# Attention trunk: who evacuates the transposed probabilities and which semaphore counts it, with attention and HGRN step schedules reordered

A Trainium2 kernel in raw Bass, reviewed for correctness before it was run.

## The reference

~~~python
import jax, jax.numpy as jnp
from jax import lax
import numpy as np
D_MODEL = 1024
BATCH = 1
SEQ = 256
DEPTH = 4
N_MIXERS = 3
SWA_HEADS = 16
SWA_KV_HEADS = 4
SWA_HEAD_DIM = 64
SWA_WINDOW = 128
SWA_QKV_DIM = (SWA_HEADS + 2 * SWA_KV_HEADS) * SWA_HEAD_DIM
HGRN_HEADS = 8
HGRN_EXPAND = 128
HGRN_HEAD_DIM = D_MODEL // HGRN_HEADS
HGRN_CHUNK = 64
HGRN_IN_DIM = 2 * HGRN_HEADS * HGRN_EXPAND + 2 * HGRN_HEADS * HGRN_HEAD_DIM
FOX_HEADS = 16
FOX_HEAD_DIM = 64
FOX_BLOCK = 128
FOX_IN_DIM = 3 * FOX_HEADS * FOX_HEAD_DIM + FOX_HEADS
FOX_FORGET_BIAS_INIT = 2.0
D_FF = 4 * D_MODEL
EPS = 1e-6
N_A = (DEPTH + 2) // 3
N_B = (DEPTH + 1) // 3
N_C = DEPTH // 3
kernel_name = "hybrid_swa_hgrn2_fox_trunk"
def rms_norm(x, g):
    xf = x.astype(jnp.float32)
    y = xf * lax.rsqrt(jnp.mean(xf * xf, axis=-1, keepdims=True) + EPS)
    return (y * g.astype(jnp.float32)).astype(x.dtype)
def swa_sink_attention(h, w_qkv, b_qkv, sinks, w_o):
    B, T, _ = h.shape
    W, KV, dh = SWA_WINDOW, SWA_KV_HEADS, SWA_HEAD_DIM
    G = SWA_HEADS // KV
    nb = T // W
    qkv = h @ w_qkv + b_qkv
    q, k, v = jnp.split(qkv, [SWA_HEADS * dh, (SWA_HEADS + KV) * dh], axis=-1)
    q = q.reshape(B, nb, W, KV, G, dh) * (dh ** -0.5)
    k = k.reshape(B, nb, W, KV, dh)
    v = v.reshape(B, nb, W, KV, dh)
    k_band = jnp.concatenate([jnp.pad(k[:, :-1], ((0, 0), (1, 0), (0, 0), (0, 0), (0, 0))), k], axis=2)
    v_band = jnp.concatenate([jnp.pad(v[:, :-1], ((0, 0), (1, 0), (0, 0), (0, 0), (0, 0))), v], axis=2)
    s = jnp.einsum('bnqhgd,bnkhd->bnhgqk', q, k_band).astype(jnp.float32)
    qi = jnp.arange(W)[:, None]
    kk = jnp.arange(2 * W)[None, :]
    rel = qi + W - kk
    in_window = (rel >= 0) & (rel < W)
    blk = jnp.arange(nb)[:, None, None]
    mask = in_window[None] & ((blk > 0) | (kk[None] >= W))
    s = jnp.where(mask[None, :, None, None], s, -jnp.inf)
    sink = sinks.astype(jnp.float32).reshape(KV, G)[None, None, :, :, None, None]
    sink = jnp.broadcast_to(sink, s.shape[:-1] + (1,))
    p = jax.nn.softmax(jnp.concatenate([s, sink], axis=-1), axis=-1)[..., :-1]
    o = jnp.einsum('bnhgqk,bnkhd->bnqhgd', p.astype(v.dtype), v_band)
    return o.reshape(B, T, SWA_HEADS * dh) @ w_o
def hgrn2_mixer(h, w_in, lb, g_norm, w_o):
    B, T, _ = h.shape
    H, K, V, C = HGRN_HEADS, HGRN_EXPAND, HGRN_HEAD_DIM, HGRN_CHUNK
    nc = T // C
    proj = h @ w_in
    q, f_logit, i_in, g = jnp.split(proj, [H * K, 2 * H * K, 2 * H * K + H * V], axis=-1)
    f = lb + (1.0 - lb) * jax.nn.sigmoid(f_logit.astype(jnp.float32))
    log_f = jnp.log(f)
    k = 1.0 - f
    def to_chunks(a, d):
        return a.astype(jnp.float32).reshape(B, nc, C, H, d).transpose(1, 0, 3, 2, 4)
    xs = (to_chunks(jax.nn.silu(q), K), to_chunks(k, K), to_chunks(i_in, V), to_chunks(log_f, K))
    causal = jnp.tril(jnp.ones((C, C), dtype=bool))[:, :, None]
    def step(S, inp):
        qc, kc, vc, gc = inp
        bcum = jnp.cumsum(gc, axis=2)
        diff = jnp.where(causal, bcum[:, :, :, None, :] - bcum[:, :, None, :, :], -jnp.inf)
        A = jnp.einsum('bhtk,bhsk,bhtsk->bhts', qc, kc, jnp.exp(diff))
        o = jnp.einsum('bhts,bhsv->bhtv', A, vc) + jnp.einsum('bhtk,bhkv->bhtv', qc * jnp.exp(bcum), S)
        b_last = bcum[:, :, -1]
        S_new = jnp.exp(b_last)[..., None] * S + jnp.einsum(
            'bhsk,bhsv->bhkv', kc * jnp.exp(b_last[:, :, None, :] - bcum), vc)
        return S_new, o
    S0 = jnp.zeros((B, H, K, V), jnp.float32)
    _, o = lax.scan(step, S0, xs)
    o = o.transpose(1, 0, 3, 2, 4).reshape(B, T, H, V)
    o = o * lax.rsqrt(jnp.mean(o * o, axis=-1, keepdims=True) + EPS)
    o = o.reshape(B, T, H * V) * g_norm.astype(jnp.float32) * jax.nn.silu(g.astype(jnp.float32))
    return o.astype(h.dtype) @ w_o
def fox_attention(h, w_in, b_in, w_o):
    B, T, _ = h.shape
    H, dh, Q = FOX_HEADS, FOX_HEAD_DIM, FOX_BLOCK
    nb = T // Q
    proj = h @ w_in + b_in
    q, k, v, f_logit = jnp.split(proj, [H * dh, 2 * H * dh, 3 * H * dh], axis=-1)
    log_f = jax.nn.log_sigmoid(f_logit.astype(jnp.float32))
    c = jnp.cumsum(log_f, axis=1).transpose(0, 2, 1)
    q = q.reshape(B, T, H, dh) * (dh ** -0.5)
    k = k.reshape(B, T, H, dh)
    v = v.reshape(B, T, H, dh)
    q_blocks = q.reshape(B, nb, Q, H, dh).transpose(1, 0, 2, 3, 4)
    c_blocks = c.reshape(B, H, nb, Q).transpose(2, 0, 1, 3)
    pos_blocks = jnp.arange(T).reshape(nb, Q)
    kpos = jnp.arange(T)
    def block(args):
        qb, cb, pb = args
        s = jnp.einsum('bqhd,bkhd->bhqk', qb, k).astype(jnp.float32)
        s = s + (cb[..., :, None] - c[..., None, :])
        s = jnp.where((pb[:, None] >= kpos[None, :])[None, None], s, -jnp.inf)
        p = jax.nn.softmax(s, axis=-1)
        return jnp.einsum('bhqk,bkhd->bqhd', p.astype(v.dtype), v)
    o = lax.map(block, (q_blocks, c_blocks, pos_blocks))
    o = o.transpose(1, 0, 2, 3, 4).reshape(B, T, H * dh)
    return o @ w_o
def setup_inputs(seed: int = 0) -> dict:
    key = jax.random.key(seed)
    ks = jax.random.split(key, 18)
    f32 = jnp.float32
    def nrm(k, shape, fan_in):
        return jax.random.normal(k, shape, f32) * (fan_in ** -0.5)
    def gain(k, shape):
        return 1.0 + 0.02 * jax.random.normal(k, shape, f32)
    fox_b_in = 0.02 * jax.random.normal(ks[16], (N_C, FOX_IN_DIM), f32)
    fox_b_in = fox_b_in.at[:, 3 * FOX_HEADS * FOX_HEAD_DIM:].add(FOX_FORGET_BIAS_INIT)
    return {
        "x": jax.random.normal(ks[0], (BATCH, SEQ, D_MODEL), f32),
        "norm_mix": gain(ks[1], (DEPTH, D_MODEL)),
        "norm_mlp": gain(ks[2], (DEPTH, D_MODEL)),
        "norm_final": gain(ks[3], (D_MODEL,)),
        "w_up": nrm(ks[4], (DEPTH, D_MODEL, D_FF), D_MODEL),
        "w_down": nrm(ks[5], (DEPTH, D_FF, D_MODEL), D_FF),
        "swa_w_qkv": nrm(ks[6], (N_A, D_MODEL, SWA_QKV_DIM), D_MODEL),
        "swa_b_qkv": 0.02 * jax.random.normal(ks[7], (N_A, SWA_QKV_DIM), f32),
        "swa_sinks": 0.5 * jax.random.normal(ks[8], (N_A, SWA_HEADS), f32),
        "swa_w_o": nrm(ks[9], (N_A, SWA_HEADS * SWA_HEAD_DIM, D_MODEL), SWA_HEADS * SWA_HEAD_DIM),
        "hgrn_w_in": nrm(ks[10], (N_B, D_MODEL, HGRN_IN_DIM), D_MODEL),
        "hgrn_lb_logits": 0.1 * jax.random.normal(ks[11], (DEPTH, HGRN_HEADS * HGRN_EXPAND), f32),
        "hgrn_g_norm": gain(ks[12], (N_B, HGRN_HEADS * HGRN_HEAD_DIM)),
        "hgrn_w_o": nrm(ks[13], (N_B, HGRN_HEADS * HGRN_HEAD_DIM, D_MODEL), HGRN_HEADS * HGRN_HEAD_DIM),
        "fox_w_in": nrm(ks[14], (N_C, D_MODEL, FOX_IN_DIM), D_MODEL),
        "fox_b_in": fox_b_in,
        "fox_w_o": nrm(ks[15], (N_C, FOX_HEADS * FOX_HEAD_DIM, D_MODEL), FOX_HEADS * FOX_HEAD_DIM),
    }
def reference(x, norm_mix, norm_mlp, norm_final, w_up, w_down,
              swa_w_qkv, swa_b_qkv, swa_sinks, swa_w_o,
              hgrn_w_in, hgrn_lb_logits, hgrn_g_norm, hgrn_w_o,
              fox_w_in, fox_b_in, fox_w_o):
    lb_soft = jax.nn.softmax(hgrn_lb_logits.astype(jnp.float32), axis=0)
    lower_bounds = jnp.cumsum(lb_soft, axis=0) - lb_soft[0]
    for i in range(DEPTH):
        h = rms_norm(x, norm_mix[i])
        m, j = i % N_MIXERS, i // N_MIXERS
        if m == 0:
            y = swa_sink_attention(h, swa_w_qkv[j], swa_b_qkv[j], swa_sinks[j], swa_w_o[j])
        elif m == 1:
            y = hgrn2_mixer(h, hgrn_w_in[j], lower_bounds[i], hgrn_g_norm[j], hgrn_w_o[j])
        else:
            y = fox_attention(h, fox_w_in[j], fox_b_in[j], fox_w_o[j])
        x = x + y
        h = rms_norm(x, norm_mlp[i])
        x = x + jnp.square(jax.nn.relu(h @ w_up[i])) @ w_down[i]
    return rms_norm(x, norm_final)
_drawn_inputs = setup_inputs
def setup_inputs(seed=0):
    import zlib
    import numpy as np
    out = dict(_drawn_inputs(seed))
    spreads = {}
    factors = {'norm_mix': 3.417,
     'norm_final': 3.018,
     'swa_sinks': 3.784,
     'hgrn_lb_logits': 8.0,
     'hgrn_g_norm': 7.35}
    for name, (base, spread) in spreads.items():
        noise = np.random.default_rng([zlib.crc32(name.encode()), seed]).standard_normal(out[name].shape)
        drawn = base * np.exp(spread * noise) if base else spread * noise
        out[name] = __import__('jax').numpy.asarray(drawn.astype(out[name].dtype))
    for name, factor in factors.items():
        out[name] = (out[name] * factor).astype(out[name].dtype)
    return out
~~~

## The kernel before

This version passed the check below.

Parts that the change does not touch are left out, as marked.

~~~python
import concourse.bass as bass
from concourse import mybir
from contextlib import ExitStack
F32 = mybir.dt.float32
F32R = mybir.dt.float32r
BF16 = mybir.dt.bfloat16
I16 = mybir.dt.int16
ALU = mybir.AluOpType
ACT = mybir.ActivationFunctionType
AX = mybir.AxisListType
P = 128
D = 1024
T = 256
DEPTH = 4
TT = T // P
KT = D // P
FF = 4 * D
EPS = 1e-6
HALF = 512
UNIT = 2048
RING = 4
RAWS = 2
PAIRS = FF // (2 * HALF)
MASKED = -1.0e30
HEADS = 16
KV_HEADS = 4
DH = 64
GROUP = 4
GROUPS = HEADS // GROUP
Q_SCALE = DH ** -0.5
HG_HEADS = 8
LEVELS = 8
MIXERS = ["swa", "hgrn", "fox"]
KIND = [MIXERS[i % 3] for i in range(DEPTH)]
MIX_UNITS = {"swa": 6, "hgrn": 16, "fox": 12}
OUT_UNITS = 4
MLP_UNITS = 8 * PAIRS
def unit_bases():
    at, mix, out, mlp = 0, [], [], []
    for kind in KIND:
        mix.append(at)
        out.append(at + MIX_UNITS[kind])
        mlp.append(at + MIX_UNITS[kind] + OUT_UNITS)
        at = mlp[-1] + MLP_UNITS
    return mix, out, mlp, at
MIX0, OUT0, MLP0, ALL_UNITS = unit_bases()
CHUNKS = {"swa": [2, 0, 1], "hgrn": [0, 2, 1, 3, 4, 5, 6, 7], "fox": [2, 0, 4, 3, 1, 5]}
def split(*units):
    return [s for n in units for s in (("round", n), ("rest", n))]
def after(n, first, second, third=None):
# ... lines 51 to 54 left out
STEPS = {
    "swa": (split(2, 3) + [("spread",), ("feat", "k", 0), ("feat", "k", 1), ("root",), ("tok", "v", 0, 0), ("tok", "v", 0, 1)]
            + after(4, [("feat", "q", 0)], [("feat", "q", 1)], [("feat", "q", 2), ("feat", "q", 3)])
            + [("feat", "q", 4), ("score", 0), ("max", 0), ("exp", 0), ("feat", "q", 5), ("scale", 0), ("feat", "q", 6)]
            + [("score", 1), ("max", 1), ("turn", 0), ("exp", 1), ("feat", "q", 7), ("scale", 1), ("value", 0)]
            + split(6) + [("round", 7), ("score", 2), ("turn", 1), ("max", 2), ("exp", 2), ("value", 1), ("scale", 2)]
            + [("outT", 0), ("score", 3), ("max", 3), ("turn", 2), ("exp", 3), ("rest", 7), ("value", 2), ("scale", 3)]
            + after(8, [("proj", 0, 0), ("turn", 3)], [("proj", 0, 1), ("value", 3)], [("proj", 0, 2), ("outT", 1)])
            + [("proj", 0, 3)] + projection(10)),
    "fox": (split(2, 3) + [("spread",), ("feat", "k", 0), ("feat", "k", 1), ("root",), ("gate",), ("feat", "k", 2), ("feat", "k", 3)]
            + after(4, [("feat", "q", 0)], [("feat", "q", 1)], [("feat", "q", 2), ("feat", "q", 3)])
            + split(6) + [("round", 7), ("tok", "v", 0, 0), ("rest", 7), ("score", 0), ("max", 0), ("exp", 0), ("tok", "v", 0, 1)]
            + [("scale", 0), ("round", 8), ("feat", "k", 4), ("rest", 8), ("turn", 0), ("round", 9), ("feat", "k", 5)]
            + [("rest", 9), ("score", 1), ("max", 1), ("exp", 1), ("value", 0), ("feat", "k", 6), ("feat", "k", 7), ("scale", 1)]
            + after(10, [("feat", "q", 4)], [("feat", "q", 5)], [("feat", "q", 6), ("feat", "q", 7)])
            + [("round", 12), ("tok", "v", 1, 0), ("rest", 12), ("score", 2), ("turn", 1), ("max", 2), ("exp", 2)]
            + [("round", 13), ("value", 1), ("rest", 13), ("scale", 2), ("score", 3), ("max", 3), ("exp", 3), ("tok", "v", 1, 1)]
            + [("scale", 3), ("turn", 2), ("outT", 0), ("value", 2)]
            + after(14, [("proj", 0, 0), ("turn", 3)], [("proj", 0, 1), ("value", 3)], [("proj", 0, 2), ("outT", 1)])
            + [("proj", 0, 3)] + projection(16)),
    "hgrn": (split(2, 3) + [("spread",), ("feat", "q", 0), ("feat", "q", 1), ("root",), ("feat", "q", 2), ("feat", "q", 3)]
             + after(4, [("feat", "f", 0)], [("feat", "f", 1)], [("feat", "f", 2), ("feat", "f", 3)])
             + [("feat", "q", 4), ("round", 6), ("feat", "q", 5), ("level", 0, 0), ("rest", 6), ("round", 7), ("feat", "q", 6)]
             + [("rest", 7), ("level", 0, 1), ("feat", "q", 7)]
             + after(8, [("feat", "f", 4), ("level", 0, 2)], [("feat", "f", 5)])
             + [("feat", "f", 6), ("level", 0, 3), ("feat", "f", 7)]
             + split(10, 11) + [("tok", "i", 0, 0), ("level", 0, 4), ("level", 1, 0), ("tok", "i", 0, 1), ("level", 0, 5), ("level", 1, 1)]
             + split(12, 13) + [("tok", "i", 1, 0), ("level", 0, 6), ("level", 1, 2), ("tok", "i", 1, 1), ("level", 0, 7), ("level", 1, 3)]
             + split(14, 15) + [("tok", "g", 0, 0), ("level", 1, 4), ("cross", 0), ("tok", "g", 0, 1), ("level", 1, 5), ("mix", 0, 0)]
             + split(16, 17) + [("mix", 0, 1), ("tok", "g", 1, 0), ("level", 1, 6), ("tok", "g", 1, 1), ("level", 1, 7)]
             + [("outT", 0), ("cross", 1), ("mix", 1, 0), ("mix", 1, 1)]
             + split(18) + [("proj", 0, 0)] + split(19) + [("proj", 0, 1), ("proj", 0, 2)]
             + [("outT", 1), ("proj", 0, 3)] + projection(20)),
}
TILE_BANKS = {("swa", "feat", "q", 6): 3, ("swa", "feat", "q", 7): 7, ("fox", "feat", "k", 4): 3, ("fox", "feat", "k", 5): 7,
              ("fox", "tok", "v", 1, 1): 3}
CHUNK_OF = {
    "swa": lambda s: 0 if s[1] in "kv" else 1 + s[2] // 4,
    "fox": lambda s: {"k": (0, 3), "q": (1, 4)}[s[1]][s[2] // 4] if s[0] == "feat" else (2, 5)[s[2]],
    "hgrn": lambda s: {"q": (0, 2), "f": (1, 3)}[s[1]][s[2] // 4] if s[0] == "feat" else {"i": 4, "g": 6}[s[1]] + s[2],
}
class Plan:
    def __init__(self):
        self.full, self.free, self.before = {}, {}, {}
        self.order = {}
        self.fills, self.last, self.counts, self.turn = [0] * 8, [None] * 8, {}, 0
        self.walk()
    def take(self, key, bank, signal, times=1, count=1):
        self.before[key] = self.last[bank]
        self.last[bank] = key
# ... lines 105 to 117 left out
    def work(self, key, signal):
        bank = TILE_BANKS.get((KIND[key[0]], *key[1:]))
        if bank is not None:
            self.take(key, bank, signal)
            return
        self.take(key, 4 + self.turn % 4, signal)
        self.turn += 1
    def walk(self):
        for c in range(2):
            self.take(("param", c), c, "cols_copied")
        for l, kind in enumerate(KIND):
            for b in range(4):
                self.take(("normT", 2 * l, b), 4 + b, "actT_lo")
            self.turn = 0
            for s in STEPS[kind]:
                if s[0] == "feat":
# ... lines 134 to 137 left out
                        self.note((l, *s), "sig_ready")
                if s[0] == "root":
                    self.work((l, *s), "spread_ready")
                if s[0] == "tok":
                    self.work((l, *s), "gate_ready" if s[1] == "g" else "v_ready")
                    if s[1] == "g":
                        self.note((l, *s), "sig_ready")
                if s[0] == "gate":
                    self.work((l, *s), "gate_rows_ready")
                    self.work((l, "gateT"), "gateT_ready")
                if s[0] == "score":
                    for b in range(3):
                        self.take((l, *s, b), b, "exp_ready")
                if s[0] == "turn":
                    for b in range(3):
                        self.take((l, *s, b), 4 + b, "turned_v" if b == 1 else "turned_a")
                if s[0] == "value":
                    self.take((l, *s, 0), 3, "o_ready_a")
                    self.take((l, *s, 1), 7, "o_ready_v")
                if s[0] == "level":
                    for t in range(TT):
                        self.take((l, *s, t), 2 * ((s[1] + s[2]) % 2) + t, "level_out")
                    self.note((l, *s), "level_q")
                    if s[2] > 0:
                        self.note((l, *s), "level_k")
                if s[0] == "cross":
                    self.take((l, *s), 0, "mixT_ready")
                if s[0] == "mix":
                    self.take((l, *s), 2 + s[2], "hg_scaled")
                if s[0] == "outT":
                    for b in (2 * s[1], 2 * s[1] + 1):
                        if kind == "hgrn":
                            self.take(("outT", l, b), 4 + b, "actT_lo")
                        else:
                            self.note(("outT", l, b), "actT_lo")
                if s[0] == "proj" and s[1] == 0:
                    self.take(("mixed", l, s[2]), s[2], "x_ready", times=s[2] < 3, count=0)
            for b in range(4):
                self.note(("mixed", l, b), "x_ready")
                self.free[("mixed", l, b)] = ("x_ready", self.counts["x_ready"])
            for b in range(4):
                self.take(("normT", 2 * l + 1, b), 4 + b, "actT_lo")
            for b in range(4):
                self.take(("up", l, b), 4 + b, "up_sum", 2 * PAIRS)
            self.counts["up_sum"] += 8 * PAIRS - 4
            for signal in ("half_ready", "wide_ready"):
# ... lines 184 to 187 left out
            for b in range(4):
                self.take(("down", l, b), b, "x_ready", 0)
ROW_MIX, ROW_MLP, ROW_LB, ROW_GN, ROW_SWA = 0, 32, 64, 96, 104
SWA_ROWS = 10
HG_LAYER = 1
SWA_LAYERS = [l for l in range(DEPTH) if KIND[l] == "swa"]
SMALLS, BCASTS = 7, 7
def build_trunk(nc, x_in, norm_mix, norm_mlp, norm_final, w_up, w_down, swa_w_qkv, swa_b_qkv, swa_sinks, swa_w_o,
# ... lines 196 to 198 left out
    with ctx:
        def sb(name, shape, dt=F32):
            return ctx.enter_context(nc.sbuf_tensor(name, shape, dt))
        def sem(name):
            return ctx.enter_context(nc.semaphore(name))
# ... lines 204 to 261 left out
        psum = ctx.enter_context(nc.psum_tensor("psum", [P, 8, HALF], F32))
# ... lines 263 to 287 left out
        actT_hi = sem("actT_hi")
        actT_lo = sem("actT_lo")
        half_ready = sem("half_ready")
        wide_ready = sem("wide_ready")
        sig_ready = sem("sig_ready")
        up_sum = sem("up_sum")
        hid_hi = sem("hid_hi")
        hid_lo = sem("hid_lo")
        feat_sum = sem("feat_sum")
        feat_ready = sem("feat_ready")
        v_ready = sem("v_ready")
        gate_ready = sem("gate_ready")
        max_ready = sem("max_ready")
        exp_ready = sem("exp_ready")
        sink_ready = sem("sink_ready")
        turned_a = sem("turned_a")
        turned_v = sem("turned_v")
        probs_ready = sem("probs_ready")
        o_ready_a = sem("o_ready_a")
        o_ready_v = sem("o_ready_v")
        level_q = sem("level_q")
        level_k = sem("level_k")
        mixT_zeroed = sem("mixT_zeroed")
        level_out = sem("level_out")
        mixT_ready = sem("mixT_ready")
        hg_sq = sem("hg_sq")
        hg_sum = sem("hg_sum")
        hg_rn = sem("hg_rn")
        hg_scaled = sem("hg_scaled")
        hg_rows = sem("hg_rows")
        gate_split = sem("gate_split")
        gate_hi_done = sem("gate_hi_done")
        gate_rows_ready = sem("gate_rows_ready")
        gateT_ready = sem("gateT_ready")
        gate_log = sem("gate_log")
        decay_ready = sem("decay_ready")
        dve_step = sem("dve_step")
        act_step = sem("act_step")
        out_done = sem("out_done")
        signals = {"cols_copied": cols_copied, "actT_lo": actT_lo, "feat_sum": feat_sum, "spread_ready": spread_ready, "v_ready": v_ready,
                   "gate_ready": gate_ready, "gate_rows_ready": gate_rows_ready, "gateT_ready": gateT_ready,
                   "exp_ready": exp_ready, "turned_a": turned_a, "turned_v": turned_v, "o_ready_a": o_ready_a,
                   "o_ready_v": o_ready_v,
                   "level_out": level_out, "mixT_ready": mixT_ready, "hg_scaled": hg_scaled, "x_ready": x_ready,
                   "up_sum": up_sum}
        block = ctx.enter_context(nc.Block())
        def bank(key, width=HALF, start=0):
            return psum[:, plan.full[key][0], start:start + width]
        def bank_of(key):
            return plan.full[key][0]
        def wait_full(engine, key):
            b, n = plan.full[key]
            engine.wait_ge(bank_full[b], n)
        def wait_free(engine, key):
            signal, n = plan.free[key]
            engine.wait_ge(signals[signal], n)
        def group_number(l, g):
# ... lines 345 to 348 left out
        def o_sums(l, g, i):
            return bank((l, "value", g, i))[DH * (g % 2):DH * (g % 2) + DH, :].rearrange("p (k t) -> p k t", k=2)
        def turned_number(l, turned, b):
            return 4 * (3 * l + turned) + b + 1
        def x_count(phase, b):
            return 4 * (phase - 1) + b + 1
# ... lines 355 to 359 left out
        UP_TILES = 8 * PAIRS
        TAILS = 2 + 4 * PAIRS
        GATES = [l for l in range(DEPTH) if KIND[l] == "hgrn"]
        def wait_unit_used(engine, n):
            l = max(m for m in range(DEPTH) if MIX0[m] <= n)
            if n < OUT0[l]:
                place = (n - MIX0[l]) // 2
                tiles = [s for s in STEPS[KIND[l]] if s[0] in ("feat", "tok") and CHUNK_OF[KIND[l]](s) == place]
                wait_full(engine, (l, *tiles[-1]))
            elif n < OUT0[l] + 2:
# ... lines 370 to 424 left out
        def _(pool):
# ... lines 426 to 466 left out
            def keys_and_queries(l, s):
# ... lines 468 to 474 left out
                if h == GROUP:
                    pool.wait_ge(level_q, plan.order["level_q", (l, "level", 0, 1)])
                    pool.wait_ge(level_k, plan.order["level_k", (l, "level", 0, 1)])
                pool.wait_ge(lower_ready, 1)
                link(nc.gpsimd.tensor_scalar(keep[:, h % GROUP, :], sigmoid, lower[:, 1, h:h + 1],
# ... lines 480 to 482 left out
            def decay_keys(l, g, j):
                for t in range(TT):
                    wait_full(pool, (l, "level", g, j, t))
                if j > 1:
                    pool.wait_ge(level_q, plan.order["level_q", (l, "level", g, j - 1)])
                size = 2 ** (j - 1)
                kv = kT[:, GROUP * g:GROUP * g + GROUP, :].rearrange("p h (b e w) -> p (h b) e w", e=2, w=size)
# ... lines 490 to 514 left out
        def _(act):
# ... lines 516 to 534 left out
            def round_unit(n):
                nc.scalar.activation(w_hi[:, n % RING, :], raw[:, n % RAWS, :], ACT.Copy).then_inc(hi_done, 1)
            def split_unit(n):
                if n >= RING:
# ... lines 539 to 548 left out
            def round_actT(name, l, gain_row, banks=range(4)):
                for b in banks:
                    key = (name, l, b)
                    if name == "outT" and KIND[l] != "hgrn":
                        wait_free(act, (l, "value", b - b % 2 + 1, b % 2))
                        nc.scalar.activation(actT[:, 2 * b:2 * b + 2, 0, :], o[:, 2 * b:2 * b + 2, :],
                                             ACT.Copy).then_inc(actT_hi, 1)
                        continue
                    wait_full(act, key)
                    if gain_row is None:
                        nc.scalar.activation(actT[:, 2 * b:2 * b + 2, 0, :], bank(key).rearrange("p (k t) -> p k t", k=2),
                                             ACT.Copy).then_inc(actT_hi, 1)
                    else:
                        for e in range(2):
                            k = 2 * b + e
                            last = nc.scalar.activation(actT[:, k, 0, :], bank(key, T, e * T), ACT.Copy,
                                                        scale=cols[:, gain_row + k:gain_row + k + 1])
                        last.then_inc(actT_hi, 1)
            def feature_tile(l, s):
# ... lines 568 to 570 left out
                if KIND[l] == "hgrn" and plan.slot_before(key):
                    act.wait_ge(feat_ready, plan.slot_before(key))
                nc.scalar.activation(half[:, slot, :], bank(key, T, T), ACT.Copy).then_inc(half_ready, 1)
                act.wait_ge(wide_ready, plan.order["wide_ready", key])
                z = wide[:, slot, :]
                if KIND[l] == "hgrn":
                    nc.scalar.activation(half[:, slot, :], z, ACT.Sigmoid).then_inc(sig_ready, 1)
                elif s[1] == "q":
                    which = SWA_LAYERS.index(l) if KIND[l] == "swa" else 2
                    nc.scalar.activation(qT[:, s[2], :], z, ACT.Identity, bias=q_bias[:, which, s[2]:s[2] + 1],
                                         scale=Q_SCALE).then_inc(feat_ready, 1)
                elif KIND[l] == "fox":
                    nc.scalar.activation(kT[:, s[2], :], z, ACT.Identity,
# ... lines 584 to 590 left out
            def softmax(l, g):
                buf = g % 2
                act.wait_ge(max_ready, group_number(l, g) + 1)
                for b in range(3):
                    key = (l, "score", g, b)
                    for e in range(GROUP if b == 0 else 2):
                        h = e if b == 0 else 2 * (b - 1) + e
                        src = bank(key, P, e * P) if b == 0 else bank(key, T, e * T)
                        dst = probs[:, buf, h, 0:P] if b == 0 else probs[:, buf, h, P:3 * P]
                        c = h if b == 0 else GROUP + h
                        last = nc.scalar.activation(dst, src, ACT.Exp, bias=neg_max[:, buf, c:c + 1],
                                                    accum_out=denom[:, buf, c:c + 1])
                    last.then_inc(exp_ready, 1)
                if KIND[l] == "swa":
                    nc.scalar.activation(sink_exp[:, buf, :], sink_shift[:, buf, :], ACT.Exp).then_inc(sink_ready, 1)
            def turn(l, g):
                for b in (0, 2):
                    key = (l, "turn", g, b)
                    wait_full(act, key)
                    nc.scalar.activation(probsT[:, g % 2, b, :, :], bank(key).rearrange("p (h s) -> p h s", h=GROUP),
                                         ACT.Copy).then_inc(turned_a, 1)
            hg_n = 0
            for l, kind in enumerate(KIND):
                sum_squares(2 * l, 0)
                if l == 0:
                    act.wait_ge(cols_copied, 2)
                round_actT("normT", 2 * l, ROW_MIX + KT * l)
                if l == 0:
                    split_unit(0)
                    sum_squares(0, 1)
                    split_unit(1)
                    act.wait_ge(lb_shifted, 1)
                    nc.scalar.activation(lb[:, 0:DEPTH, :], lb[:, 0:DEPTH, :], ACT.Exp).then_inc(lb_exp, 1)
                    act.wait_ge(bias_ready, 1)
                else:
                    sum_squares(2 * l, 1)
                for s in STEPS[kind]:
# ... lines 628 to 632 left out
                    elif s[0] == "root":
                        act.wait_ge(rnorm_ready, TT * (2 * l + 1))
                    elif s[0] == "outT":
                        if kind != "hgrn" and s[1] == 0:
                            wait_full(act, (l, *[m for m in STEPS[kind] if m[0] in ("feat", "tok")][-1]))
                        round_actT("outT", l, ROW_GN if kind == "hgrn" else None, (2 * s[1], 2 * s[1] + 1))
                    elif s[0] == "tok" and s[1] == "i":
                        wait_full(act, key)
                        nc.scalar.activation(v[:, s[3], s[2] * HALF:(s[2] + 1) * HALF], bank(key), ACT.Copy,
                                             scale=rnorm[:, s[3]:s[3] + 1]).then_inc(v_ready, 1)
                    elif s[0] == "tok" and s[1] == "g":
                        wait_full(act, key)
                        nc.scalar.activation(gate[:, s[3], s[2] * HALF:(s[2] + 1) * HALF], bank(key), ACT.Sigmoid,
                                             scale=rnorm[:, s[3]:s[3] + 1]).then_inc(sig_ready, 1)
                    elif s[0] == "gate":
                        act.wait_ge(gateT_ready, 1)
                        z = fox_tmp[:, 1, :]
                        link(nc.scalar.activation(fox_tmp[:, 2, :], z, ACT.Abs))
                        link(nc.scalar.activation(fox_tmp[:, 2, :], fox_tmp[:, 2, :], ACT.Exp, scale=-1.0))
                        nc.scalar.activation(fox_tmp[:, 3, :], fox_tmp[:, 2, :], ACT.Ln, bias=1.0).then_inc(gate_log, 1)
                    elif s[0] == "exp":
                        softmax(l, s[1])
                    elif s[0] == "value":
                        wait_full(act, (l, *s, 0))
                        nc.scalar.activation(o_of(s[1], 0), o_sums(l, s[1], 0), ACT.Copy).then_inc(o_ready_a, 1)
                    elif s[0] == "turn":
                        turn(l, s[1])
                    elif s[0] == "mix":
                        wait_full(act, key)
                        if hg_n:
# ... lines 663 to 669 left out
                if l == 0:
                    act.wait_ge(bcast_full, 16 * BCASTS)
                    nc.scalar.activation(gate_whi[:], gate_w[:], ACT.Copy).then_inc(gate_hi_done, 1)
                def mlp_pair(i, last):
                    def split_in_loop(j):
# ... lines 675 to 684 left out
                    for n in range(9):
                        if n < 8:
                            b, full = plan.full["up", l, n % 4]
                            act.wait_ge(bank_full[b], i * 2 + (full + n // 4))
                            nc.scalar.activation(half[:, n % 4, :], psum[:, b, T:2 * T], ACT.Copy).then_inc(half_ready, 1)
                        if n > 0:
                            act.wait_ge(wide_ready, i * 8 + (plan.order["wide_ready", (l, "mlp")] + n))
                            nc.scalar.activation(hidden[:, (n - 1) // 4, (n - 1) % 4, 0, :], wide[:, (n - 1) % 4, :],
                                                 ACT.Copy).then_inc(hid_hi, 1)
                        if n in (1, 3, 4):
                            split_in_loop({1: 3, 3: 4, 4: 5}[n])
# ... lines 696 to 705 left out
        def _(dve):
# ... lines 707 to 719 left out
            def add_to_x(l, name, b):
# ... lines 721 to 733 left out
                nc.vector.scalar_tensor_tensor(xs, psum[:, b, :], rnorm[:, t:t + 1], xs, ALU.mult,
                                               ALU.add).then_inc(x_ready, 1)
            def rest_actT(name, l, turned, gain_row, banks=range(4)):
                for b in banks:
                    key = (name, 2 * l + turned // 2 if name == "normT" else l, b)
                    dve.wait_ge(actT_hi, turned_number(l, turned, b))
                    if gain_row is None:
                        nc.vector.tensor_tensor(actT[:, 2 * b:2 * b + 2, 1, :], o[:, 2 * b:2 * b + 2, :],
# ... lines 742 to 780 left out
            def feature_tile(l, s):
# ... lines 782 to 787 left out
                nc.vector.tensor_tensor(z, z, spread[:], ALU.mult).then_inc(wide_ready, 1)
            def level(l, g, j):
                heads = slice(GROUP * g, GROUP * g + GROUP)
                for t in range(TT):
                    wait_full(dve, (l, "level", g, j, t))
                if j == 0:
                    nc.vector.tensor_tensor(qT[:, heads, :], qT[:, heads, :], keep, ALU.mult).then_inc(level_q, 1)
                else:
                    dve.wait_ge(level_q, plan.order["level_q", (l, "level", g, j - 1)])
                    size = 2 ** (j - 1)
                    qv = qT[:, heads, :].rearrange("p h (b e w) -> p (h b) e w", e=2, w=size)
# ... lines 799 to 804 left out
                for t in range(TT):
                    key = (l, "level", g, j, t)
                    if j > 0:
                        wait_free(dve, (l, "level", g, j - 1, t))
                    mask = level_mask[:, j:j + 1, :].bitcast(I16).to_broadcast([P, GROUP, P])
                    nc.vector.copy_predicated(mixT[:, heads, t * P:(t + 1) * P], mask,
                                              bank(key).rearrange("p (h t) -> p h t", h=GROUP)).then_inc(level_out, 1)
            def max_of_scores(l, g):
# ... lines 813 to 829 left out
                nc.vector.tensor_tensor(sink_shift[:, buf, :].rearrange("p (b h) -> p b h", b=2), nm,
                                        sinks[:, a:a + 1, hs].to_broadcast([P, 2, GROUP]), ALU.add).then_inc(max_ready, 1)
            def scale(l, g):
                buf = g % 2
                dve.wait_ge(exp_ready, 3 * (group_number(l, g) + 1))
                if KIND[l] == "swa":
                    which = GROUPS * SWA_LAYERS.index(l) + g
                    dve.wait_ge(sink_ready, which + 1)
                    link(nc.vector.tensor_tensor(denom[:, buf, :], denom[:, buf, :], sink_exp[:, buf, :], ALU.add))
                link(nc.vector.reciprocal(inv_denom[:, buf, :], denom[:, buf, :]))
                for h in range(GROUP):
                    for t, ks in enumerate((slice(0, P), slice(P, 3 * P))):
                        last = nc.vector.tensor_scalar(probs[:, buf, h, ks], probs[:, buf, h, ks],
                                                       inv_denom[:, buf, GROUP * t + h:GROUP * t + h + 1], None, ALU.mult)
                last.then_inc(probs_ready, 1)
            def turn(l, g):
                key = (l, "turn", g, 1)
                wait_full(dve, key)
                nc.vector.tensor_copy(probsT[:, g % 2, 1, :, :],
                                      bank(key).rearrange("p (h s) -> p h s", h=GROUP)).then_inc(turned_v, 1)
            def forget_gates(l):
                link(nc.vector.memset(gate_rows, 0.0))
                key = (l, "gate")
                wait_full(dve, key)
                for t in range(TT):
                    last = nc.vector.scalar_tensor_tensor(gate_rows[:, t, 0:HEADS], bank(key, HEADS, t * HEADS),
                                                          rnorm[:, t:t + 1], gate_bias[:], ALU.mult, ALU.add)
                last.then_inc(gate_rows_ready, 1)
                key = (l, "gateT")
                wait_full(dve, key)
                z = fox_tmp[:, 1, :]
                nc.vector.tensor_copy(z, psum[0:HEADS, bank_of(key), 0:T]).then_inc(gateT_ready, 1)
                dve.wait_ge(gate_log, 1)
                link(nc.vector.tensor_scalar(z, z, 0.0, None, ALU.min))
                link(nc.vector.tensor_tensor(fox_tmp[:, 2, :], z, fox_tmp[:, 3, :], ALU.subtract))
# ... lines 865 to 873 left out
            for l, kind in enumerate(KIND):
# ... lines 875 to 879 left out
                for s in STEPS[kind]:
# ... lines 881 to 883 left out
                    elif s[0] == "spread":
                        wait_full(dve, (l, "root"))
                        nc.vector.tensor_copy(spread[:], bank((l, "root"), T)).then_inc(spread_ready, 1)
                        dve.wait_ge(spread_ready, l + 1)
                    elif s[0] == "outT":
                        rest_actT("outT", l, 1, ROW_GN if kind == "hgrn" else None, (2 * s[1], 2 * s[1] + 1))
                    elif s[0] == "proj" and s[1] == 1:
                        add_to_x(l, "mixed", s[2])
                    elif s[0] == "feat":
                        feature_tile(l, s)
                    elif s[0] == "tok" and s[1] == "v":
                        wait_full(dve, key)
                        if kind == "swa":
# ... lines 897 to 902 left out
                            parts = [(v[:, s[3], cs], bank(key), v_bias[:, cs])]
                        for dst, src, bias in parts:
                            last = nc.vector.scalar_tensor_tensor(dst, src, rnorm[:, s[3]:s[3] + 1], bias, ALU.mult, ALU.add)
                        last.then_inc(v_ready, 1)
                    elif s[0] == "tok" and s[1] == "g":
                        cs = slice(s[2] * HALF, (s[2] + 1) * HALF)
                        dve.wait_ge(sig_ready, plan.order["sig_ready", key])
                        nc.vector.scalar_tensor_tensor(gate[:, s[3], cs], bank(key), rnorm[:, s[3]:s[3] + 1],
                                                       gate[:, s[3], cs], ALU.mult, ALU.mult).then_inc(gate_ready, 1)
                    elif s[0] == "gate":
                        forget_gates(l)
                    elif s[0] == "max":
                        max_of_scores(l, s[1])
                    elif s[0] == "scale":
                        scale(l, s[1])
                    elif s[0] == "turn":
                        turn(l, s[1])
                    elif s[0] == "value":
                        wait_full(dve, (l, *s, 1))
                        nc.vector.tensor_copy(o_of(s[1], 1), o_sums(l, s[1], 1)).then_inc(o_ready_v, 1)
                    elif s[0] == "level":
                        level(l, s[1], s[2])
                    elif s[0] == "cross":
                        heads = slice(GROUP * s[1], GROUP * s[1] + GROUP)
                        wait_full(dve, key)
                        nc.vector.tensor_copy(crossT[:, heads, :],
                                              bank(key).rearrange("p (h t) -> p h t", h=GROUP)).then_inc(mixT_ready, 1)
                    elif s[0] == "mix":
                        g, t = s[1], s[2]
                        hg_n += 1
                        dve.wait_ge(hg_sq, hg_n)
                        nc.vector.tensor_reduce(hg_sumsq[:], wide[:, 0:2, :].rearrange("p a (h n) -> p (a h) n", n=P),
# ... lines 935 to 988 left out
        def _(pe):
# ... lines 990 to 1015 left out
            def out_transposes(l, part):
                for t in range(TT):
                    pe.wait_ge(hg_rows, 4 * GATES.index(l) + 2 * part + t + 1)
                    for b in (2 * part, 2 * part + 1):
# ... lines 1020 to 1026 left out
                        if t == TT - 1:
                            last.then_inc(bank_full[bank_of(key)], 1)
            def wait_actT(l, turned, k):
                if k % 2 == 0:
                    pe.wait_ge(actT_lo, turned_number(l, turned, k // 2))
            def feature_major(b, cols_of, wait_act, wait_weights):
                for k in range(KT):
# ... lines 1034 to 1050 left out
            def score(l, g):
# ... lines 1052 to 1057 left out
                for b in range(3):
# ... lines 1059 to 1079 left out
                    nc.tensor.matmul(bank(key).rearrange("p (h s) -> p h s", h=heads), ident_h[:],
                                     mask.to_broadcast([P, heads, keys]), start=False, stop=True,
                                     skip_group_check=True).then_inc(bank_full[b], 1)
            def turn(l, g):
                pe.wait_ge(probs_ready, group_number(l, g) + 1)
                for b in range(3):
# ... lines 1086 to 1089 left out
                    last.then_inc(bank_full[bank_of(key)], 1)
            def value(l, g):
                for b in range(3):
                    wait_free(pe, (l, "turn", g, b))
                wait_free(pe, (l, "tok", "v", 0 if KIND[l] == "swa" else g // 2, 1))
                for i in range(2):
                    key = (l, "value", g, i)
# ... lines 1097 to 1106 left out
                    last.then_inc(bank_full[bank_of(key)], 1)
            def level(l, g, j):
                if j == 0:
                    pe.wait_ge(feat_ready, plan.order["feat_ready", (l, "feat", "f", GROUP * g + GROUP - 1)])
                else:
                    pe.wait_ge(level_q, plan.order["level_q", (l, "level", g, j - 1)])
                    if j > 1:
                        pe.wait_ge(level_k, plan.order["level_k", (l, "level", g, j - 1)])
                for t in range(TT if j < LEVELS else 1):
                    key = (l, "level", g, j, t) if j < LEVELS else (l, "cross", g)
# ... lines 1117 to 1122 left out
                    last.then_inc(bank_full[bank_of(key)], 1)
            def mix(l, g, t):
                key = (l, "mix", g, t)
                take_bank(key)
                wait_free(pe, (l, "level", g, LEVELS - 1, TT - 1))
                wait_free(pe, (l, "cross", g))
                wait_free(pe, (l, "tok", "i", g, 1))
                for h in range(GROUP):
                    head = GROUP * g + h
# ... lines 1132 to 1249 left out
_INS = ["x", "norm_mix", "norm_mlp", "norm_final", "w_up", "w_down", "swa_w_qkv", "swa_b_qkv", "swa_sinks", "swa_w_o",
        "hgrn_w_in", "hgrn_lb_logits", "hgrn_g_norm", "hgrn_w_o", "fox_w_in", "fox_b_in", "fox_w_o"]
def kernel(**inputs):
# ... lines 1253 to 1257 left out
    for name in _INS:
        a = np.ascontiguousarray(inputs[name])
        arrays[f"in_{name}"] = a
        args.append(nc.dram_tensor(f"in_{name}", a.shape, mybir.dt.from_np(a.dtype), kind="ExternalInput").ap())
    args.append(nc.dram_tensor("out", (1, T, D), F32, kind="ExternalOutput").ap())
# ... lines 1263 to 1266 left out
~~~

## The change

The three PSUM banks of transposed probabilities of a head group were copied out by two engines, ScalarE for banks 0 and 2 and VectorE for bank 1. The change gives all three copies to ScalarE and counts them on one semaphore, `turned`, so VectorE has less to do between softmax scaling steps. In the fox layer the third turn is listed ahead of the last scale. In the HGRN layer the splitting of output-weight units 16 and 17 is spread among the gate tiles and levels instead of standing ahead of `("mix", 0, 1)`.

~~~diff
--- before.py
+++ after.py
@@ -68,9 +68,9 @@
             + [("rest", 9), ("score", 1), ("max", 1), ("exp", 1), ("value", 0), ("feat", "k", 6), ("feat", "k", 7), ("scale", 1)]
             + after(10, [("feat", "q", 4)], [("feat", "q", 5)], [("feat", "q", 6), ("feat", "q", 7)])
             + [("round", 12), ("tok", "v", 1, 0), ("rest", 12), ("score", 2), ("turn", 1), ("max", 2), ("exp", 2)]
             + [("round", 13), ("value", 1), ("rest", 13), ("scale", 2), ("score", 3), ("max", 3), ("exp", 3), ("tok", "v", 1, 1)]
-            + [("scale", 3), ("turn", 2), ("outT", 0), ("value", 2)]
+            + [("turn", 2), ("scale", 3), ("outT", 0), ("value", 2)]
             + after(14, [("proj", 0, 0), ("turn", 3)], [("proj", 0, 1), ("value", 3)], [("proj", 0, 2), ("outT", 1)])
             + [("proj", 0, 3)] + projection(16)),
     "hgrn": (split(2, 3) + [("spread",), ("feat", "q", 0), ("feat", "q", 1), ("root",), ("feat", "q", 2), ("feat", "q", 3)]
              + after(4, [("feat", "f", 0)], [("feat", "f", 1)], [("feat", "f", 2), ("feat", "f", 3)])
@@ -80,9 +80,10 @@
              + [("feat", "f", 6), ("level", 0, 3), ("feat", "f", 7)]
              + split(10, 11) + [("tok", "i", 0, 0), ("level", 0, 4), ("level", 1, 0), ("tok", "i", 0, 1), ("level", 0, 5), ("level", 1, 1)]
              + split(12, 13) + [("tok", "i", 1, 0), ("level", 0, 6), ("level", 1, 2), ("tok", "i", 1, 1), ("level", 0, 7), ("level", 1, 3)]
              + split(14, 15) + [("tok", "g", 0, 0), ("level", 1, 4), ("cross", 0), ("tok", "g", 0, 1), ("level", 1, 5), ("mix", 0, 0)]
-             + split(16, 17) + [("mix", 0, 1), ("tok", "g", 1, 0), ("level", 1, 6), ("tok", "g", 1, 1), ("level", 1, 7)]
+             + [("mix", 0, 1), ("tok", "g", 1, 0), ("level", 1, 6)] + split(16)
+             + [("tok", "g", 1, 1), ("level", 1, 7)] + split(17)
              + [("outT", 0), ("cross", 1), ("mix", 1, 0), ("mix", 1, 1)]
              + split(18) + [("proj", 0, 0)] + split(19) + [("proj", 0, 1), ("proj", 0, 2)]
              + [("outT", 1), ("proj", 0, 3)] + projection(20)),
 }
@@ -149,9 +150,9 @@
                     for b in range(3):
                         self.take((l, *s, b), b, "exp_ready")
                 if s[0] == "turn":
                     for b in range(3):
-                        self.take((l, *s, b), 4 + b, "turned_v" if b == 1 else "turned_a")
+                        self.take((l, *s, b), 4 + b, "turned")
                 if s[0] == "value":
                     self.take((l, *s, 0), 3, "o_ready_a")
                     self.take((l, *s, 1), 7, "o_ready_v")
                 if s[0] == "level":
@@ -299,10 +300,9 @@
         gate_ready = sem("gate_ready")
         max_ready = sem("max_ready")
         exp_ready = sem("exp_ready")
         sink_ready = sem("sink_ready")
-        turned_a = sem("turned_a")
-        turned_v = sem("turned_v")
+        turned = sem("turned")
         probs_ready = sem("probs_ready")
         o_ready_a = sem("o_ready_a")
         o_ready_v = sem("o_ready_v")
         level_q = sem("level_q")
@@ -325,9 +325,9 @@
         act_step = sem("act_step")
         out_done = sem("out_done")
         signals = {"cols_copied": cols_copied, "actT_lo": actT_lo, "feat_sum": feat_sum, "spread_ready": spread_ready, "v_ready": v_ready,
                    "gate_ready": gate_ready, "gate_rows_ready": gate_rows_ready, "gateT_ready": gateT_ready,
-                   "exp_ready": exp_ready, "turned_a": turned_a, "turned_v": turned_v, "o_ready_a": o_ready_a,
+                   "exp_ready": exp_ready, "turned": turned, "o_ready_a": o_ready_a,
                    "o_ready_v": o_ready_v,
                    "level_out": level_out, "mixT_ready": mixT_ready, "hg_scaled": hg_scaled, "x_ready": x_ready,
                    "up_sum": up_sum}
         block = ctx.enter_context(nc.Block())
@@ -603,13 +603,13 @@
                     last.then_inc(exp_ready, 1)
                 if KIND[l] == "swa":
                     nc.scalar.activation(sink_exp[:, buf, :], sink_shift[:, buf, :], ACT.Exp).then_inc(sink_ready, 1)
             def turn(l, g):
-                for b in (0, 2):
+                for b in range(3):
                     key = (l, "turn", g, b)
                     wait_full(act, key)
                     nc.scalar.activation(probsT[:, g % 2, b, :, :], bank(key).rearrange("p (h s) -> p h s", h=GROUP),
-                                         ACT.Copy).then_inc(turned_a, 1)
+                                         ACT.Copy).then_inc(turned, 1)
             hg_n = 0
             for l, kind in enumerate(KIND):
                 sum_squares(2 * l, 0)
                 if l == 0:
@@ -841,13 +841,8 @@
                     for t, ks in enumerate((slice(0, P), slice(P, 3 * P))):
                         last = nc.vector.tensor_scalar(probs[:, buf, h, ks], probs[:, buf, h, ks],
                                                        inv_denom[:, buf, GROUP * t + h:GROUP * t + h + 1], None, ALU.mult)
                 last.then_inc(probs_ready, 1)
-            def turn(l, g):
-                key = (l, "turn", g, 1)
-                wait_full(dve, key)
-                nc.vector.tensor_copy(probsT[:, g % 2, 1, :, :],
-                                      bank(key).rearrange("p (h s) -> p h s", h=GROUP)).then_inc(turned_v, 1)
             def forget_gates(l):
                 link(nc.vector.memset(gate_rows, 0.0))
                 key = (l, "gate")
                 wait_full(dve, key)
@@ -914,10 +909,8 @@
                     elif s[0] == "max":
                         max_of_scores(l, s[1])
                     elif s[0] == "scale":
                         scale(l, s[1])
-                    elif s[0] == "turn":
-                        turn(l, s[1])
                     elif s[0] == "value":
                         wait_full(dve, (l, *s, 1))
                         nc.vector.tensor_copy(o_of(s[1], 1), o_sums(l, s[1], 1)).then_inc(o_ready_v, 1)
                     elif s[0] == "level":
~~~

## The check

The check is the build for the chip, then a run in the instruction-level simulator with its race detector on. The run must end, and the outputs must be finite and agree with the reference within bounds. The ways it can end:

A. it passes
B. a data race: two accesses to the same memory (SBUF, PSUM or DRAM) that nothing orders, a PSUM bank conflict among them
C. a semaphore race: a wait that different increments can meet, or an increment or clear that is not ordered with a wait and can change what the wait sees
D. deadlock or hang: instructions wait on each other for ever, whether the build finds the cycle, the simulator stops, or the run times out
E. NaN or inf turns up in an output or on the way
F. wrong values: finite, but they differ from the reference by more than the check allows
G. a read of memory that was never written or still holds another tile's data, or an access out of bounds
H. the build refuses the kernel: no space, an operand or instruction that the hardware rules do not allow, or a check of the builder such as low-precision accumulation
I. the chip stops the program with an error

## The review, before the run

**The `turned` count.** `walk` calls `self.take((l, *s, b), 4 + b, "turned")` for b = 0, 1, 2. ScalarE's `turn` now runs `for b in range(3)` with `.then_inc(turned, 1)`, in the same step order. Turn m therefore frees its banks at 3m+1, 3m+2 and 3m+3, and the total is 3 layers × 4 groups × 3 = 36. One in-order engine makes every increment, so no wait can be met by the wrong one. `signals` has the new key, and every visible use of the old names is replaced. The name `turned` is also a parameter of `turned_number`, `rest_actT` and `wait_actT`, but it only shadows there. ScalarE's `turn` sees the semaphore.

**probsT, read after write.** PE `value` does `wait_free(pe, (l, "turn", g, b))` for all three b, so it sees all three copies.

**probsT, write after read.** This deserves the least trust. VectorE used to write slice 1 after waiting for `(l, "value", g, 1)`, while ScalarE's `value` step waits only for `(l, *s, 0)`. ScalarE's write in turn(g+2) must follow both halves of PE's value(g). It first does `wait_full(act, key)` on turn(g+2), which PE issues after value(g): value 0 stands before turn 2, and value 1 before turn 3, in both the swa and fox lists. PE matmuls complete in program order (the Trainium skill, "TensorE: Matmul & The Clock Gate"). Slices 0 and 2 already relied on exactly this in the version that passed. Closed.

**What VectorE lost by no longer waiting on the turn.**
- `scale(g+2)` rewrites `probs` after `exp_ready`. ScalarE's exp(g+2) follows its own turn(g), which waits for PE's transposes of that buffer. Safe.
- `max` rewrites `neg_max` and `sink_shift` after scale(g-2) waited on `exp_ready` and `sink_ready`. Safe.
- `rest_actT("outT", ...)` overwrites `actT`, which PE's tiles read. It waits on `actT_hi`, which ScalarE raises after `wait_full` on the last feat or tok tile. The `o` slices written by VectorE come back through `wait_free(act, (l, "value", ...))`. Safe.
- VectorE no longer touches `probsT` or banks 4 to 6 for turns. The next user of each of those banks, such as a later turn or `normT`, waits on `turned` through the plan.

**Fox order.** The swap is `turn 2` against `scale 3`. Only VectorE acts on `scale`; only PE and ScalarE now act on `turn`. No engine's own sequence changes apart from the removed VectorE copy. Turn 2 needs `probs_ready` of group 2, and scale 2 comes before score 3, so there is no cycle. `scale` takes no bank, so bank assignment is unchanged.

**HGRN order.** Every non-split step keeps its relative order, so `self.turn`, the banks and the noted counts stay the same. Units still split in the order 14, 15, 16, 17, 18, 19, as the raw and weight rings need. Unit 16 reuses the slot of unit 12 and unit 17 that of unit 13. Both belong to place 6, so `wait_unit_used` waits for `("tok", "g", 0, 1)`, which is already past. Unit 18 reuses the slot of unit 14, place 7, and still follows `("tok", "g", 1, 1)`. PE first needs units 16 and 17 in `proj`, after `split(18)`.

**Adjacent mixes.** `mix 0 0` and `mix 0 1` now stand next to each other, and both use `wide[:, 0:2, :]` and `hg_sumsq`. Part of the guard after `if hg_n:` is not shown. However, `("mix", 1, 0), ("mix", 1, 1)` were already adjacent in the passing version, so the guard cannot depend on a split between them.

**Deadlock.** ScalarE at round 16 waits for a raw load that needs unit 14 finished, and that was split earlier. VectorE's rest 16 waits for that round. Its `tok g 1 0` waits for a sigmoid that ScalarE does before round 16. All these waits point backwards in the shared step list.

**Legality and numerics.** ScalarE may read PSUM (the Trainium skill, "PSUM — Partial Sum Buffer"). The copy has the same shape, dtype and function as for banks 0 and 2. VectorE's dispatch already skips steps such as `score` and `exp`, so an unhandled `turn` is a no-op.

Chances: A 92%, B 3%, C 1%, D 2%, E 0.3%, F 0.7%, G 0.3%, H 0.5%, I 0.2%.

Forecast: A

## The result

The version passed the check.

## Why

The run passed, so the build, the race detector and the value bounds all accepted the change. No variant with a part left out was run. The reasons below come from reading the code.

**One semaphore, one incrementing engine.** The plan books all three banks with `self.take((l, *s, b), 4 + b, "turned")`, and ScalarE alone increments, in `for b in range(3)` with `.then_inc(turned, 1)`. Plan and engine follow the same step list and the same bank order. With the default `count=1`, turn m (from 0) frees its banks at 3m+1, 3m+2 and 3m+3, and the last value is 3 layers × 4 groups × 3 = 36. The body of `take` is partly left out, so this numbering is read from its arguments.

Two slips stood close by (neither was run):
- Keeping VectorE's copy of bank 1 but counting it on `turned`. A wait meant for bank 4 could then be met by the copy of bank 5, because nothing orders the two engines' increments.
- Leaving ScalarE's loop at `(0, 2)` while the plan counts three. In the swa list `("turn", 0)` stands before `("value", 0)`. PE's `value` would wait for `turned` to reach 3 with only 2 ever counted for that turn. ScalarE would then stop at its own `value` step, waiting on PE.

**probsT used again.** Slice 1 of `probsT[:, g % 2, ...]` used to be rewritten by VectorE, whose own step `wait_full(dve, (l, *s, 1))` covered both value halves. ScalarE's `value` step waits only for `(l, *s, 0)`. What orders the new write is `wait_full(act, key)` on turn g+2. PE issues that turn after all of value g in both lists, and its matmuls complete in order. Slices 0 and 2 rested on this before the change. A step list with turn g+2 ahead of value g would break it (not run).

**probs used again.** ScalarE's exp of group g+2 overwrites the buffer that PE's turn g reads. ScalarE has passed turn g by then, and each of its copies waited for PE's full bank. `("turn", 0)` precedes `("exp", 2)`, and `("turn", 1)` precedes `("exp", 3)`, in both lists.

**The fox swap.** `scale` is work for VectorE only, and VectorE no longer has a `turn` branch. Moving `("turn", 2)` ahead of `("scale", 3)` therefore changes no engine's own sequence in the code shown. `scale` takes no bank, so the plan is the same too. With VectorE's copy still in place, the swap would have reordered that engine's work.

**HGRN units.** Units 14 to 19 are still split in ascending order. With `RING = 4`, units 16 and 17 reuse the slots of 12 and 13, which belong to place 6. The last tile of that place is `("tok", "g", 0, 1)`, listed well before `split(16)`. Unit 18 reuses the slot of unit 14, of place 7, and still comes after `("tok", "g", 1, 1)`. The first `proj` still follows `split(18)`. A `split(18)` moved ahead of `("tok", "g", 1, 1)` would have had to wait for PE to finish that tile, and without such a wait could have overwritten weights in use (not run).

**Adjacent mixes.** `("mix", 0, 0)` and `("mix", 0, 1)` now touch, and both use `wide[:, 0:2, :]` and `hg_sumsq`. The pair `("mix", 1, 0), ("mix", 1, 1)` was already adjacent in the version that passed.

The evidence does not settle how the omitted guard after `if hg_n:` works, how close the outputs came to the bound, or whether the change saves time.

## On a chip

No chip run is shown. The Trainium skill's page "PSUM — Partial Sum Buffer" says that two engines on one bank and quadrant at once raise an error on silicon; the code keeps PE and ScalarE apart for the turns on banks 4 to 6 by `wait_full` and `turned`, and the race detector found no fault there. Whether moving a third of the turn copies to ScalarE pays off in time is open, as nothing shown measures it.

## The review in hindsight

The forecast was right. The deciding step was the one under "probsT, write after read". It noticed that ScalarE's `value` step waits for only one half of the sum, then found the order elsewhere: `wait_full(act, key)` on the later turn, which PE issues after both halves of the earlier value. It confirmed this against the passing version, where slices 0 and 2 already depended on it.

The adjacent-mix argument was also sound. With the guard not visible, it used a pair in the same list that had passed without a split between.

The count of 36 and the ring arithmetic for units 16 to 18 hold against the printed `RING`, `CHUNK_OF` and step lists. The review also saw that the fox swap leaves each engine's own sequence alone once VectorE's copy is gone, so this edit needed no timing argument. No real flaw stands out.

## What to carry to other kernels

When work moves from one engine to another, list every wait that the old engine passed before that work, and show which wait of the new engine implies the same order; it may be an indirect one through a third engine. When two semaphores merge and a wait counts only part of the increments that can have landed by then, check that compute instructions of one engine make all the increments, or that something orders the increments, in the order in which the thresholds were counted. When a shared step list is reordered, project it onto each engine: swapping two adjacent steps that no engine has in common changes no engine's own sequence, but any bank or count plan walked from the same list needs checking too, and weight splits need checking against the ring slot they reuse.
